# A change to a kernel

A Trainium2 kernel in raw Bass. Each change is traced through the code before it is run; then its result is given, and at the end why.

## The inputs

From the reference program:

~~~python
D_MODEL = 1024
BATCH = 1
SEQ = 256
DEPTH = 2
HEAD_DIM = 64
SWA_Q_HEADS = 8
SWA_KV_HEADS = 2
SWA_WINDOW = 128
MOBA_HEADS = 8
MOBA_BLOCK = 256
MOBA_TOPK = 3
MOBA_Q_CHUNK = 32
D_FF = 4 * D_MODEL
ROPE_THETA = 10000.0
NORM_EPS = 1e-6
NEG_INF = -1e30
SWA_Q_W = SWA_Q_HEADS * HEAD_DIM
SWA_KV_W = SWA_KV_HEADS * HEAD_DIM
MOBA_W = MOBA_HEADS * HEAD_DIM
IN_SPLITS = [SWA_Q_W, SWA_KV_W, SWA_KV_W, MOBA_W, MOBA_W, MOBA_W, D_MODEL, D_MODEL]
IN_W = int(sum(IN_SPLITS))
IN_OFFSETS = [int(o) for o in np.cumsum(IN_SPLITS)[:-1]]
_gather_bh = jax.vmap(jax.vmap(_take_blocks))
GRID_W = 64
CTX_LEN = 256
EPS = 1e-6
N_MIXERS = 3
POOL_SLOT, ATTN_SLOT, SGU_SLOT = 0, 1, 2
N_POOL_LAYERS = len(range(POOL_SLOT, DEPTH, N_MIXERS))
N_ATTN_LAYERS = len(range(ATTN_SLOT, DEPTH, N_MIXERS))
N_SGU_LAYERS = len(range(SGU_SLOT, DEPTH, N_MIXERS))
CTX_LAST_READER = max([i for i in range(DEPTH) if i % N_MIXERS == ATTN_SLOT], default=-1)
POOL_WINDOWS = (2, 4, 8, 16)
def setup_inputs(seed=0):
    out = dict(first_inputs(seed))
    for name, value in second_inputs(seed + 1).items():
        if name != "x":
            out[name + "_2"] = value
    return out
def setup_inputs(seed=0):
    import zlib
    import numpy as np
    out = dict(_drawn_inputs(seed))
    spreads = {}
    factors = {'rms_mix': 7.011,
     'q_norm_swa': 8.0,
     'k_norm_swa': 8.0,
     'q_norm_moba': 8.0,
     'k_norm_moba': 8.0,
     'swa_sinks': 8.0,
     'ctx_2': 3.568,
     'norm1_g_2': 8.0,
     'norm2_g_2': 5.165,
     'pool_b_2': 7.707,
     'pool_ls_2': 8.0,
     'attn_qg_2': 8.0,
     'attn_kg_2': 8.0,
     'moe_brg_2': 21.959,
     'moe_bre_2': 8.0}
    for name, (base, spread) in spreads.items():
        noise = np.random.default_rng([zlib.crc32(name.encode()), seed]).standard_normal(out[name].shape)
        drawn = base * np.exp(spread * noise) if base else spread * noise
        out[name] = __import__('jax').numpy.asarray(drawn.astype(out[name].dtype))
    for name, factor in factors.items():
        out[name] = (out[name] * factor).astype(out[name].dtype)
    return out
~~~

## The kernel

This version passes the check below. Parts that the changes do not touch are left out, as marked.

~~~python
from contextlib import ExitStack
from itertools import islice
import numpy as np
import concourse.bass as bass
from concourse import mybir
F32 = mybir.dt.float32
F32R = mybir.dt.float32r
I32 = mybir.dt.int32
ALU = mybir.AluOpType
ACT = mybir.ActivationFunctionType
AX = mybir.AxisListType
P = 128
D = 1024
DT = D // P
S = 256
S2 = 512
HD = 64
UC = 256
UNIT = DT * UC
RAW_SLOTS = 4
SPLIT_SLOTS = 3
ACCS = 4
# ... lines 23 to 32 left out
IN_GROUP = N_EXP // N_GROUP
TILES = (7, 5)
OVER = tuple(n - N_GROUP for n in TILES)
SLOTS = tuple(n * IN_GROUP for n in TILES)
# ... lines 37 to 53 left out
MASK_W = P + S
C_CAUSAL = C_FIXED
C_SWA = C_CAUSAL + MASK_W
C_COS2 = C_SWA + MASK_W
# ... lines 58 to 61 left out
def constants():
# ... lines 63 to 65 left out
    half = HD // 2
    for m in range(P):
        first = m % HD < half
        c[m + half if first else m - half, C_ROT1 + m] = -1 if first else 1
    quarter = HD // 4
    for m in range(P):
        first = m % half < quarter
# ... lines 73 to 104 left out
    for g in range(4):
        half_w = 1 << g
        first, past = np.clip(tok - half_w, 0, S), np.clip(tok + half_w, 0, S)
# ... lines 108 to 115 left out
    def on(self, *name):
        self.value += self.step
        assert self.values.get(name, self.value) == self.value, name
        self.values[name] = self.value
        return self.sem, self.step
    def at(self, *name):
        return self.sem, self.values.get(name, 0)
# ... lines 123 to 129 left out
        self.engine, self.seen = engine, {}
        self.dma_start = engine.dma_start
    def wait_ge(self, sem, value):
        assert value > 0
        if self.seen.get(id(sem), 0) < value:
            self.seen[id(sem)] = value
            self.engine.wait_ge(sem, value)
# ... lines 137 to 157 left out
def plain(ap):
    return ap.bitcast(F32)
# ... lines 160 to 200 left out
def loading_order():
# ... lines 202 to 222 left out
    last = iter(mods[early:])
# ... lines 224 to 240 left out
        self.acc, self.before, self.last, self.previous = {}, {}, {}, {}
# ... lines 242 to 297 left out
def build(nc, a, out):
    with ExitStack() as ctx:
        at = [-(-nc.sbuf_base // 64) * 64]
        def sb(name, shape, dt=F32, offset=None):
            size = 4 * int(np.prod(shape[1:]))
            if offset is None:
                offset = at[0]
                at[0] += -(-size // 64) * 64
                assert at[0] <= nc.sbuf_usable_end, (name, at[0], nc.sbuf_usable_end)
            return nc.alloc_sbuf_tensor_at(name, shape, dt, offset=offset), offset
        raw, _ = sb("raw", [P, RAW_SLOTS, UNIT])
        w_hi, w_hi_at = sb("w_hi", [P, SPLIT_SLOTS, DT, UC], F32R)
        w_lo, w_lo_at = sb("w_lo", [P, SPLIT_SLOTS, DT, UC], F32R)
        x, _ = sb("x", [P, DT, S2])
        h_hi2, big1 = sb("h_hi2", [P, DT, S2], F32R)
        h_lo2, _ = sb("h_lo2", [P, DT, S2], F32R)
        h_hi1, _ = sb("h_hi1", [P, DT, S], F32R, offset=big1)
        h_lo1, _ = sb("h_lo1", [P, DT, S], F32R, offset=big1 + 8192)
        att_room, _ = sb("att_room", [P, 8, D], F32, offset=big1)
        gate_tanh, _ = sb("gate_tanh", [P, 16, S], F32, offset=big1 + 16384)
        u_hi2, big2 = sb("u_hi2", [P, DT, S2], F32R)
        u_lo2, _ = sb("u_lo2", [P, DT, S2], F32R)
        u_hi1, _ = sb("u_hi1", [P, DT, S], F32R, offset=big2)
        u_lo1, _ = sb("u_lo1", [P, DT, S], F32R, offset=big2 + 8192)
        u_hiB, _ = sb("u_hiB", [P, DT, S], F32R, offset=big2 + 16384)
        u_loB, _ = sb("u_loB", [P, DT, S], F32R, offset=big2 + 24576)
        qk, _ = sb("qk", [P, 16, S], F32, offset=big2 + 16384)
        q_att, _ = sb("q_att", [P, 8, S], F32, offset=big2 + 16384)
        k_att, _ = sb("k_att", [P, 4, S2], F32, offset=big2 + 24576)
        by_token, _ = sb("by_token", [P, 4, D], F32, offset=big2)
        window_tab, _ = sb("window_tab", [P, 4, 2, S], F32, offset=big2 + 16384)
        tokens_in, _ = sb("tokens_in", [P, 2, D], F32, offset=big2)
        ctx_in, _ = sb("ctx_in", [P, 2, D], F32, offset=big1 + 16384)
        v_tok, v_tok_at = sb("v_tok", [P, 1280])
        acc, acc_at = sb("acc", [P, ACCS, D])
        tmp, tmp_at = sb("tmp", [P, 8, 512])
        gu_hi = [sb("gu_hi0", [P, DT, 512], F32R, offset=big1)[0], sb("gu_hi1", [P, DT, 512], F32R, offset=w_hi_at)[0]]
        gu_lo = [sb("gu_lo0", [P, DT, 512], F32R, offset=big1 + 16384)[0],
                 sb("gu_lo1", [P, DT, 512], F32R, offset=w_lo_at)[0]]
        dn_hi, _ = sb("dn_hi", [P, 2, D], F32R, offset=w_hi_at + 16384)
# ... lines 338 to 343 stand in the diff
        is_row, _ = sb("is_row", [P, 4, P], F32R, offset=big2 + 30720)
        told_room, _ = sb("told_room", [P, 4 * (TILES[0] + 1)], F32R, offset=big2 + 16384 + 4 * 1920)
        gate_told, _ = sb("gate_told", [P, 4, TILES[0] * IN_GROUP], F32, offset=big2 + 16384 + 4 * 1792)
        h_row, _ = sb("h_row", [P, 3, D], F32, offset=big2)
        ht_hi, _ = sb("ht_hi", [P, 2, DT, P], F32R, offset=big2 + 12288)
        ht_lo = [sb("ht_lo0", [P, DT, P], F32R, offset=big2 + 24576)[0], sb("ht_lo1", [P, DT, P], F32R, offset=big2 + 20480)[0]]
        y_row0, _ = sb("y_row0", [P, D], F32, offset=big2 + 28672)
        y_row1, _ = sb("y_row1", [P, D], F32, offset=tmp_at + 4 * 2048)
        y_row = [y_row0, y_row1]
        y_last_row, _ = sb("y_last_row", [P, D], F32, offset=big2 + 16384)
        y_tok = [h_row[:, 0], h_row[:, 1], h_row[:, 2], y_last_row[:]]
        y_hi, _ = sb("y_hi", [P, D], F32R, offset=big1)
# ... lines 356 to 372 stand in the diff
        cond, _ = sb("cond", [P, 3, DT])
        cond_t, _ = sb("cond_t", [P, 3, DT])
        sink, _ = sb("sink", [P, 16])
        stats, _ = sb("stats", [P, 16, 12])
# ... lines 377 to 382 stand in the diff
        def signal(name, step=1):
            return Signal(ctx.enter_context(nc.semaphore(name)), step)
        in_raw = [signal(f"in_raw{i}", 16) for i in range(RAW_SLOTS)]
# ... lines 386 to 388 left out
        in_masks, in_window, in_rope = (signal(n, 16) for n in ("in_masks", "in_window", "in_rope"))
# ... lines 390 to 398 left out
        multiplied, turned, summed, scored, weighed = (signal(n) for n in (
            "multiplied", "turned", "summed", "scored", "weighed"))
        w_rounded, copied, rounded, root, expd = (signal(n) for n in (
            "w_rounded", "copied", "rounded", "root", "expd"))
        w_rest, mod_v, mod_col, added, rest, shaped, stat, routed = (signal(n) for n in (
            "w_rest", "mod_v", "mod_col", "added", "rest", "shaped", "stat", "routed"))
        pooled = signal("pooled")
        signals = [*in_raw, *in_rows, *in_tokens, in_ident, in_cst, in_pos, in_small, in_masks, in_window, in_rope,
                   *stored, *in_h_row, *in_down, *in_raw_over, *in_down_over, h_kept, *y_kept, no_row, *in_y_tok, multiplied,
                   turned, summed, scored, weighed, w_rounded, copied, rounded, root, expd, w_rest, mod_v, mod_col, added, rest, shaped, stat, routed,
# ... lines 409 to 441 left out
        NORMS = {("a", 0): ([0], 0, h_hi1, h_lo1), ("m", 0): ([0], 3, h_hi1, h_lo1),
# ... lines 443 to 448 left out
        JOBS = ["kv", "k", "k", "q", "q", "q", "q", "v", "v"]
# ... lines 450 to 457 left out
        def head_rows(first, head):
            tile = head // 2
            at_ = 4 * (tile % 2) + head % 2
# ... lines 461 to 468 left out
        SPANS = (slice(0, P), slice(P, P + S))
# ... lines 470 to 488 left out
        def routing(T, over):
            views, first = {}, 0
            for name, rows_, wide in (
# ... lines 492 to 495 left out
                    ("mine4", T, 4), ("ov", 4, 1), ("low", 4, 4), ("before", 4, 1), ("upto", 4, 1), ("shift", 4, 1),
                    ("base4", T, 4), ("far", T, 4), ("row", T, 4), ("at_row", T, 4), ("pos", T, 1), ("half", T, 1),
                    ("tile", T, 1), ("line", T, 1), ("is_tile", T, 8), ("who", over, 4), ("over", over, 1),
                    ("base", over, 1), ("experts", over, 4)):
                ap = steps_room[:, first:first + rows_ * wide]
                views[name] = ap if wide == 1 else ap.rearrange("p (i c) -> p i c", c=wide)
                first += rows_ * wide
            assert first <= 1792, first
# ... lines 504 to 507 left out
        def split_before(g):
            if g <= POOL_UNIT:
                return (g - SPLIT_SLOTS,) if g >= SPLIT_SLOTS else None
            if g < QKV + 3:
# ... lines 512 to 518 stand in the diff
            if kind == "d":
                return a["moe_wd_2"][layer, e_].rearrange("(p k) c -> p k c", k=2)
            w = a["moe_wg_2"] if kind == "g" else a["moe_wu_2"]
            return w[layer, e_].rearrange("(p k) c -> p k c", k=DT)
# ... lines 523 to 527 left out
        def emptied(p):
# ... lines 529 to 533 left out
            if gone[0] == "w":
                return [(w_rounded, gone[1:]), (w_rest, (*gone[1:], 1))]
            if gone[2] == 0:
                return [(w_rounded, gone), (pooled, ("low", *gone[:2], 1))]
            return [(w_rounded, gone), (w_rest, (*gone, 1))]
# ... lines 539 to 543 left out
        def sync_program(e):
            for v, name in enumerate(("c", "c_2", "c_ctx_2")):
                src = a[name] if name == "c_ctx_2" else a[name][0]
                e.dma_start(rows[8 * v:8 * v + 8, 2, :], src.rearrange("(r c) -> r c", c=P)).then_inc(
                    *in_rows[2].on("all" if v == 2 else name))
            for p, (_, item) in enumerate(order):
# ... lines 550 to 557 left out
                if kind in ("w", "mod") or item[2] < N_EXP:
# ... lines 559 to 561 left out
                    if kind == "w":
                        dst = raw[:, slot, :].rearrange("p (k c) -> p k c", c=UC)
                        for part, (k0, k, src) in enumerate(units[item[1]]):
                            last = part == len(units[item[1]]) - 1
                            e.dma_start(dst[:, k0:k0 + k, :], src).then_inc(
                                *in_raw[slot].on(p, "all" if last else part))
                    elif kind == "mod":
                        _, layer, chunk, pair = item
                        src = mod_sources[layer][2 * pair * P:(2 * pair + 2) * P, chunk * D:(chunk + 1) * D]
                        e.dma_start(raw[:, slot, :].rearrange("p (k c) -> p k c", c=D),
                                    src.rearrange("(k p) c -> p k c", p=P)).then_inc(*in_raw[slot].on(p, "all"))
# ... lines 573 to 575 left out
                if kind == "u" and 2 <= item[2] < N_EXP + 2:
# ... lines 577 to 579 left out
                    if s >= 4:
                        e.wait_ge(*multiplied.at("d", layer, s - 4))
                    e.dma_start(dn_raw[:, s % 2], expert_source("d", layer, s - 2)).then_inc(
# ... lines 583 to 589 left out
        def tensor_program(e):
# ... lines 591 to 594 left out
            def mm(o, lhs, rhs, start, stop):
                return e.matmul(o, lhs, rhs, start=start, stop=stop, skip_group_check=True)
# ... lines 597 to 600 left out
            def sum_rows(n):
# ... lines 602 to 605 left out
                for i, key in enumerate(table.batches[n]):
                    for half in range(2):
                        at_ = 32 * (2 * i + half)
# ... lines 609 to 612 left out
            def mod_product(p, item):
                _, layer, chunk, pair = item
                src = raw[:, p % RAW_SLOTS, :].rearrange("p (k c) -> p k c", c=D)
# ... lines 616 to 619 left out
                for k in range(2):
                    for half in range(2):
                        at_ = 32 * (2 * k + half)
# ... lines 623 to 628 left out
            def leading_product(p, item):
                _, layer, chunk, pair = item
                src = raw[:, p % RAW_SLOTS, :].rearrange("p (k c) -> p k c", c=D)
                e.wait_ge(*shaped.at("lead"))
                e.wait_ge(*in_raw[p % RAW_SLOTS].at(p, "all"))
                for k in range(2):
                    for half in range(2):
                        at_ = 32 * (2 * k + half)
# ... lines 637 to 747 left out
            def first_phase(l, j):
# ... lines 749 to 759 left out
                else:
                    n = 4 if kind == "k" else 2
                    for c in range(n):
                        first = (4 - n + c) * P
# ... lines 764 to 773 left out
            def values(l, j):
                for m in ((0, 1) if JOBS[j] == "v" else (1,)):
# ... lines 776 to 778 left out
                    src = tmp[:, 2 * (j % 4) + (JOBS[j] == "kv"), S * m:S * m + S]
# ... lines 780 to 820 left out
            def attention1(l):
# ... lines 822 to 824 left out
                for k in range(10):
# ... lines 826 to 843 left out
                    if 1 <= k <= 8:
                        for h in (2 * k - 2, 2 * k - 1):
# ... lines 846 to 848 left out
                            for j, (qt, kt) in enumerate(BLOCKS):
                                first = SPANS[qt].start + kt * P
# ... lines 851 to 991 left out
            def moe(layer):
                stage = ("e", layer)
                sets = len(NORMS[stage][0])
                T, slots, h = 2 * sets, SLOTS[layer], h_all[layer]
# ... lines 996 to 1051 left out
                def gates_and_ups(s):
                    t, b, at_ = s // IN_GROUP, 2 + s % 2, s % 2
                    hh, hl = ht_hi[:, t % 2], ht_lo[t % 2]
                    claim(b)
                    e.wait_ge(*rounded.at("ht", layer, t))
                    e.wait_ge(*w_rounded.at("g", layer, s))
                    e.wait_ge(*w_rounded.at("u", layer, s))
                    for i in range(DT + 1):
                        if i < DT:
                            mm(psum[:, b, :], hh[:, i, :], gu_hi[at_][:, i, :], i == 0, False)
                        if i >= 1:
                            k = i - 1
                            e.wait_ge(*rest.at("ht", layer, t))
# ... lines 1065 to 1075 left out
                    d.then_inc(*multiplied.on("gu", layer, s))
                    freed[b] = [(shaped, ("hid", layer, s))]
                def turn_hidden(s):
# ... lines 1079 to 1083 left out
                    freed[4] = [(rest, ("ut", layer, s))]
# ... lines 1085 to 1090 left out
                    freed[7] = [(copied, ("here", layer))]
                def downs(s):
                    at_, first, last = s % 2, s % IN_GROUP == 0, s % IN_GROUP == IN_GROUP - 1
                    if first:
# ... lines 1095 to 1113 stand in the diff
                    b = Y_BANKS[t]
                    claim(b)
                    for i in range(T):
                        e.wait_ge(*in_y_tok[i].at(layer))
                        mm(psum[:, b, i * P:(i + 1) * P], y_tok[i][:, t * P:(t + 1) * P], ident, i == 0, False)
                def last_rows(t):
# ... lines 1120 to 1123 left out
                    e.wait_ge(*rest.at("y", layer, t // 4))
# ... lines 1125 to 1128 left out
                for s in range(slots):
# ... lines 1130 to 1134 left out
                turn_hidden(slots - 1)
                downs(slots - 1)
                freed[5] = [(rest, ("y", layer, 0))]
                freed[6] = [(rest, ("y", layer, 1))]
# ... lines 1139 to 1247 left out
            for k in range(10):
                if k < 8:
                    for h in (2 * k, 2 * k + 1):
                        claim(2 * (h % 2))
                        claim(2 * (h % 2) + 1)
                        e.wait_ge(*pooled.at("q2", h // 4))
# ... lines 1254 to 1282 left out
            for j in range(4):
                product(WO + j, j, S, u_hi1, u_lo1, lambda k: e.wait_ge(*rounded.at("o", 2, k)),
                        lambda k: e.wait_ge(*rest.at("o", 2, k)))
# ... lines 1286 to 1292 left out
        def scalar_program(e):
            taken = set()
            def mod_rows_out(g):
                for n in table.rows[g]:
# ... lines 1297 to 1303 left out
                    e.activation(mod_rows[0:w, :], psum[0:w, 7, :], ACT.Copy).then_inc(*copied.on("mod_rows", n))
            def feed(g, items=None):
                if g >= 1:
                    mod_rows_out(g - 1)
                for p, item in table.feeds[g] if items is None else items:
                    slot = p % RAW_SLOTS
                    if item[0] == "w":
# ... lines 1311 to 1313 left out
                        if before is not None:
                            e.wait_ge(*multiplied.at(*before))
                        e.activation(flat_unit(w_hi[:, split_slot(u)]), raw[:, slot, :], ACT.Copy).then_inc(
                            *w_rounded.on(u))
            def round_expert(kind, layer, s):
                if kind == "d":
                    e.wait_ge(*(in_down_over if s >= N_EXP else in_down)[s % 2].at(layer, s))
# ... lines 1321 to 1327 stand in the diff
                e.activation(gate_up(0, s, kind == "u"),
                             raw[:, p % RAW_SLOTS, :].rearrange("p (k c) -> p k c", c=UC), ACT.Copy).then_inc(
                    *w_rounded.on(kind, layer, s))
            def square(stage, t, n):
# ... lines 1332 to 1343 left out
            def modulate(stage, t):
                sets, chunk, hi, _ = NORMS[stage]
                for i, row in enumerate(sets):
                    c = slice(i * S, (i + 1) * S)
# ... lines 1348 to 1350 left out
                    e.activation(o, tmp[:, t % 4, c], ACT.Identity, bias=column(row, chunk, t)).then_inc(
                        *rounded.on("h", stage, t, i))
            def par_columns(block):
                e.wait_ge(*turned.at("par", block))
                n = N_ROWS[block]
                e.activation(par[:, block, 0:n], psum[:, 0, 0:n], ACT.Copy).then_inc(*copied.on("par", block))
            def features(set_, t, b):
                e.wait_ge(*turned.at("f", set_, t))
                e.activation(x[:, t, set_ * S:(set_ + 1) * S], psum[:, b, 0:S], ACT.Copy).then_inc(
                    *copied.on("f", set_, t))
            e.dma_start(cst[:, 0:P], a["consts"][:, 0:P]).then_inc(*in_ident.on("ident"))
# ... lines 1362 to 1378 left out
            def project(l, j):
                g = LAYER * l + j
                src = psum[:, j % 3, :]
                A, B, kind = 2 * (j % 4), 2 * (j % 4) + 1, JOBS[j]
                e.wait_ge(*multiplied.at(g))
                if j >= 4:
# ... lines 1385 to 1387 left out
                    e.wait_ge(*pooled.at("qk", l, before))
                if kind in ("q", "k"):
                    e.activation(tbuf(A), src, ACT.Square).then_inc(*copied.on("sq", l, j))
                if kind in ("q", "k"):
                    e.wait_ge(*copied.at("par", 3))
                    e.activation(tbuf(B), src, ACT.Copy, scale=small_gain(gain_row(l, j))).then_inc(
                        *copied.on("n", l, j))
                if kind == "kv":
                    e.activation(tmp[:, A, S:512], src[:, 0:S], ACT.Square).then_inc(*copied.on("sq", l, j))
# ... lines 1397 to 1556 left out
            e.wait_ge(*multiplied.at(POOL_UNIT))
# ... lines 1558 to 1566 left out
            def moe(layer):
                stage = ("e", layer)
                T, slots = 2 * len(NORMS[stage][0]), SLOTS[layer]
# ... lines 1570 to 1572 left out
                e.activation(logit_rows[:, 0:T * P], psum[:, 4, 0:T * P], ACT.Copy).then_inc(
                    *copied.on("logit_rows", layer))
                for i in range(T):
# ... lines 1576 to 1578 left out
                    e.activation(o, psum[:, b:b + 2, :], ACT.Copy).then_inc(*copied.on("h_row", layer, i))
# ... lines 1580 to 1584 left out
                if layer == 1:
                    e.wait_ge(*multiplied.at(WO + 3))
# ... lines 1587 to 1590 left out
                def rows_high(t):
                    e.wait_ge(*turned.at("row", layer, t))
                    e.activation(ht_hi[:, t % 2], psum[:, 0:2, :].rearrange("p b (k c) -> p (b k) c", c=P),
                                 ACT.Copy).then_inc(*rounded.on("ht", layer, t))
                def last_high():
                    e.wait_ge(*multiplied.at("d", layer, slots - 1))
                    for c in range(2):
                        e.activation(y_hi[:, c * 512:(c + 1) * 512], psum[:, 5 + c, :], ACT.Copy).then_inc(
                            *copied.on("y", layer, TILES[layer] - 1, c))
                def keep_rows(t):
                    e.wait_ge(*multiplied.at("d", layer, IN_GROUP * t + IN_GROUP - 1))
                    if t >= 2:
                        e.wait_ge(*y_kept[t % 2].at(layer, t - 2))
                    e.activation(y_row[t % 2][:], psum[:, 5:7, :].rearrange("p b c -> p (b c)"), ACT.Copy).then_inc(
# ... lines 1605 to 1609 left out
                for s in range(slots):
                    t, c = s // IN_GROUP, s % IN_GROUP
                    e.wait_ge(*multiplied.at("gu", layer, s))
# ... lines 1613 to 1616 left out
                    if s + 2 < slots:
# ... lines 1618 to 1621 left out
                    if s == 2:
                        e.wait_ge(*turned.at("here", layer))
                        e.activation(flat2(here_t[:, 0:T, :]), psum[:, 7, 0:T * P], ACT.Copy).then_inc(
                            *copied.on("here", layer))
                    round_expert("d", layer, s)
# ... lines 1627 to 1635 stand in the diff
                def store(i):
                    e.wait_ge(*turned.at("out", i))
                    e.activation(tmp[:, 2 * i:2 * i + 2, :], psum[:, 4 + 2 * i:6 + 2 * i, :], ACT.Copy).then_inc(
# ... lines 1639 to 1651 left out
            e.wait_ge(*multiplied.at(g0))
            for m in range(2):
                e.activation(tbuf(2 * m), psum[:, m, :], ACT.Square).then_inc(*copied.on("sq2k", m))
            for m in range(2):
                e.activation(tbuf(2 * m + 1), psum[:, m, :], ACT.Copy, scale=small_gain(9)).then_inc(*copied.on("n2k", m))
# ... lines 1657 to 1661 left out
            e.wait_ge(*multiplied.at(g0 + 1))
            for m in range(2):
                e.activation(tbuf(4 + m), psum[:, 2 + m, :], ACT.Copy).then_inc(*copied.on("v2", m))
            feed(g0 + 2)
            def queries2(j):
                A, B = (6, 7) if j % 2 == 0 else (4, 5)
                src = psum[:, 2 + j % 2, :]
                e.wait_ge(*multiplied.at(g0 + 2 + j))
# ... lines 1670 to 1672 left out
                elif j >= 2:
                    e.wait_ge(*pooled.at("q2", j - 2))
                e.activation(tbuf(A), src, ACT.Square).then_inc(*copied.on("sq2q", j))
                e.activation(tbuf(B), src, ACT.Copy, scale=small_gain(8)).then_inc(*copied.on("n2q", j))
# ... lines 1677 to 1681 left out
            for m in range(2):
                e.wait_ge(*turned.at("v2", m))
                e.activation(vv[:, :, m * P:(m + 1) * P], psum[:, 6 + m, :].rearrange("p (i c) -> p i c", c=P),
                             ACT.Copy).then_inc(*copied.on("v2t", m))
# ... lines 1686 to 1693 left out
            for m in range(2):
                for i in range(2):
                    e.wait_ge(*turned.at("kd2", m, i))
                    e.activation(k_att[:, 2 * m + i, :], psum[:, (0, 1, 4, 5)[2 * m + i], :], ACT.Copy).then_inc(
# ... lines 1698 to 1700 left out
            def turned2(h):
# ... lines 1702 to 1704 left out
                e.activation(att_room[:, 4 + h % 4, :], psum[:, 4:6, :].rearrange("p b c -> p (b c)"), ACT.Copy).then_inc(
# ... lines 1706 to 1737 left out
        def vector_program(e):
# ... lines 1739 to 1767 left out
            def feed(g, items=None):
                if g >= 0:
                    columns(g - 1)
                for p, item in (table.feeds[g] if items is None else items):
                    slot = p % RAW_SLOTS
                    if item[0] == "w":
                        u = item[1]
                        e.wait_ge(*w_rounded.at(u))
                        for half in range(2):
                            k = slice(half * DT // 2, (half + 1) * DT // 2)
                            part = slice(half * UNIT // 2, (half + 1) * UNIT // 2)
                            e.tensor_tensor(flat_unit(w_lo[:, split_slot(u), k]), raw[:, slot, part],
                                            plain(flat_unit(w_hi[:, split_slot(u), k])), ALU.subtract).then_inc(
                                *w_rest.on(u, half))
# ... lines 1782 to 1785 left out
                    src = raw[:, slot, :].rearrange("p (k c) -> p k c", c=D)
                    for n, (which, row) in enumerate(conditions(layer, chunk)):
                        a_buf = acc[:, table.acc[row, chunk], :]
                        for k in range(2):
                            s = cond[:, which, 2 * pair + k:2 * pair + k + 1]
                            e.wait_ge(*in_raw[slot].at(p, "all"))
                            if pair == 0 and k == 0:
# ... lines 1793 to 1795 left out
                                e.tensor_scalar(a_buf, src[:, k, :], s, None, ALU.mult).then_inc(*mod_v.on(p, n, k))
                            else:
                                if k:
                                    e.wait_ge(*mod_v.at(p, n, 0))
                                else:
                                    e.wait_ge(*mod_v.at(table.previous[p], n, 1))
# ... lines 1802 to 1818 stand in the diff
                e.reciprocal(rstd_col[:, 0:n // P], rstd_col[:, 0:n // P]).then_inc(*shaped.on("rstd", stage))
            def modulate(stage):
                sets, chunk, hi, lo = NORMS[stage]
                for t in range(DT + 1):
                    if t < DT:
                        for i, row in enumerate(sets):
                            c = slice(i * S, (i + 1) * S)
# ... lines 1826 to 1832 left out
                        if lo is None and t >= 3:
                            e.wait_ge(*rounded.at("h", stage, t - 3, len(sets) - 1))
                    if t and lo is not None:
                        for i, row in enumerate(sets):
                            c = slice(i * S, (i + 1) * S)
                            e.wait_ge(*rounded.at("h", stage, t - 1, i))
                            e.scalar_tensor_tensor(out=lo[:, t - 1, c], in0=tmp[:, (t - 1) % 4, c],
                                                   scalar=column(row, chunk, t - 1), in1=plain(hi[:, t - 1, c]),
                                                   op0=ALU.add, op1=ALU.subtract).then_inc(
                                *rest.on("h", stage, t - 1, i))
# ... lines 1843 to 1867 left out
            def angles():
# ... lines 1869 to 1878 left out
                e.tensor_tensor(w_route[:, :, :, 20:32].rearrange("p l k c -> p (l k) c"), zero, zero,
                                ALU.subtract).then_inc(*shaped.on("route_pad"))
# ... lines 1881 to 2128 left out
                then(e.tensor_tensor, v["low"], cst[:, C_LOWER:C_LOWER + 16].rearrange("p (i c) -> p i c", c=4),
                     spread(v["ov"], 1, [P, 4, 4]), ALU.mult)
                ready()
                then(e.tensor_reduce, v["before"], v["low"], AX.X, ALU.add)
# ... lines 2133 to 2145 left out
                then(e.tensor_scalar, v["half"], v["pos"], 1.0 / P, -127.0 / 256, ALU.mult, ALU.add)
# ... lines 2147 to 2223 left out
            def moe(layer):
                rows_of_sets = NORMS["e", layer][0]
                T, slots = 2 * len(rows_of_sets), SLOTS[layer]
                modulate(("e", layer))
                route(layer)
                def rows_low(t):
                    e.wait_ge(*rounded.at("ht", layer, t))
                    e.tensor_tensor(ht_lo[t % 2][:], psum[:, 0:2, :].rearrange("p b (k c) -> p (b k) c", c=P),
                                    plain(ht_hi[:, t % 2]), ALU.subtract).then_inc(*rest.on("ht", layer, t))
# ... lines 2233 to 2236 left out
                e.tensor_copy(gate_rows[:, 0:slots], psum[:, 5, 0:slots]).then_inc(*routed.on("all", layer))
                e.wait_ge(*routed.at("all", layer))
                for s in range(slots):
# ... lines 2240 to 2248 left out
                        rows_low(t + 1)
                    if s + 2 < slots:
                        split_expert("g", layer, s + 2)
# ... lines 2252 to 2259 stand in the diff
                    e.tensor_tensor(y_lo[:, half], psum[:, 5 + c, :], plain(y_hi[:, half]), ALU.subtract).then_inc(
                        *rest.on("y", layer, c))
                for t in range(DT):
# ... lines 2263 to 2266 left out
                    for i, row in enumerate(rows_of_sets):
                        c = slice(i * S, (i + 1) * S)
# ... lines 2269 to 2290 left out
            for m in range(2):
                e.wait_ge(*turned.at("rot2k", m))
                e.wait_ge(*in_rope.at("rope"))
                e.tensor_tensor(tmp[:, 2 * m, 0:S], psum[:, 4 + m, 0:S], rope_tab[:, 1, :], ALU.mult).then_inc(
# ... lines 2295 to 2340 left out
        def pool_program(e):
            def square_pair(stage, t):
# ... lines 2343 to 2346 left out
                e.tensor_tensor(o, o, tbuf(4 + (t + 1) % 4, n), ALU.add).then_inc(*pooled.on("sq", stage, t))
            def rotate(l, j):
# ... lines 2349 to 2355 left out
                e.tensor_tensor(wide(b_), wide(b_), spread(rope_tab[:, 0, :], 1, [P, m, S]), ALU.mult).then_inc(
                    *pooled.on("cos", l, j))
                e.wait_ge(*shaped.at("sin", l, j))
                e.wait_ge(*pooled.at("cos", l, j))
                e.tensor_tensor(o, b_, a_, ALU.add).then_inc(*pooled.on("qk", l, j))
            def param_rows(name, block, row, src, n):
                e.dma_start(rows[row:row + n, block, :], src.rearrange("(r c) -> r c", c=P)).then_inc(
                    *in_rows[block].on(name))
            e.dma_start(cst[:, P:C_IOTA], a["consts"][:, P:C_IOTA]).then_inc(*in_cst.on("cst"))
# ... lines 2365 to 2368 left out
            for half in range(2):
                c = slice(half * HD, (half + 1) * HD)
                for j, name in enumerate(("q_norm_swa", "k_norm_swa", "q_norm_moba", "k_norm_moba")):
                    e.dma_start(rows[2 * j:2 * j + 2, 3, c], a[name]).then_inc(*in_rows[3].on(name, half))
                for j, name in enumerate(("attn_qg_2", "attn_kg_2")):
                    e.dma_start(rows[8 + j:9 + j, 3, c], a[name]).then_inc(*in_rows[3].on(name, half))
# ... lines 2375 to 2378 left out
            e.wait_ge(*w_rounded.at(0))
            e.dma_start(pos_i, a["positions"][0].partition_broadcast(P)).then_inc(*in_pos.on("pos"))
            e.wait_ge(*w_rest.at(1, 1))
            e.dma_start(cst[:, C_IOTA:C_FIXED], a["consts"][:, C_IOTA:C_FIXED]).then_inc(*in_cst.on("all"))
            e.dma_start(masks[:].rearrange("p a c -> p (a c)"),
                        a["consts"][:, C_CAUSAL:C_CAUSAL + 2 * MASK_W]).then_inc(*in_masks.on("masks"))
            e.wait_ge(*w_rest.at(2, 1))
# ... lines 2386 to 2396 left out
            def layer(l):
# ... lines 2398 to 2409 left out
                for i in range(33):
                    if i:
                        what, g, j = mlp[i - 1]
                        if what == "down" and g == 3:
                            square_pair(nxt, 2 * j)
                        if l == 1 and (what, g, j) == ("down", 2, 3):
# ... lines 2416 to 2423 stand in the diff
            for set_ in range(2):
                part = x[:, DT // 2:, set_ * S:(set_ + 1) * S]
                e.tensor_tensor(part, part, spread(gain[:, set_, DT // 2:], 2, [P, DT // 2, S]), ALU.add).then_inc(
                    *pooled.on("x_bias", set_))
            for t in range(0, DT, 2):
                square_pair(("e", 0), t)
            for i in range(2):
                e.dma_start(y_dram[i][(TILES[i] - 1) * P:, :], a["consts"][0:1, C_ZERO:C_ZERO + D]).then_inc(*no_row.on(i))
            def moe(layer):
                T, slots = 2 * len(NORMS["e", layer][0]), SLOTS[layer]
                def split_first(kind):
                    e.wait_ge(*w_rounded.at(kind, layer, 0))
                    src = raw[:, ring_of[kind, layer, 0], :].rearrange("p (k c) -> p k c", c=UC)
                    for half in range(2):
                        k = slice(half * DT // 2, (half + 1) * DT // 2)
                        e.tensor_tensor(gate_up(1, 0, kind == "u")[:, k], src[:, k],
                                        plain(gate_up(0, 0, kind == "u")[:, k]), ALU.subtract).then_inc(
                            *pooled.on("low", kind, layer, half))
# ... lines 2442 to 2449 left out
                def gather_kept():
# ... lines 2451 to 2454 left out
                    e.wait_ge(*multiplied.at("gu", layer, slots - 5))
# ... lines 2456 to 2466 left out
                for s in range(slots):
# ... lines 2468 to 2471 left out
                    if N_EXP <= s + 1 < slots:
                        e.wait_ge(*multiplied.at("d", layer, s - 1))
                        gather_weights("d", s + 1, dn_raw[:, (s + 1) % 2].rearrange("p k c -> p (k c)"),
                                       in_down_over[(s + 1) % 2], layer, s + 1)
                    if s == slots - 3:
                        gather_kept()
                    for kind in ("g", "u"):
                        if N_EXP <= s + 4 < slots:
                            p = place_of[kind, layer, s + 4]
                            for sig, name in emptied(p):
# ... lines 2482 to 2487 stand in the diff
            def rotate_keys(m):
                b_ = tmp[:, 2 * m + 1, 0:S]
                e.wait_ge(*turned.at("rot2k", m))
                e.wait_ge(*in_rope.at("rope"))
                e.tensor_tensor(b_, b_, rope_tab[:, 0, :], ALU.mult).then_inc(*pooled.on("cos2k", m))
                e.wait_ge(*shaped.at("sin2k", m))
                e.wait_ge(*pooled.at("cos2k", m))
                e.tensor_tensor(tmp[:, 2 * m, 0:S], tmp[:, 2 * m, 0:S], b_, ALU.add).then_inc(*pooled.on("k2", m))
            def rotate_queries(j):
# ... lines 2497 to 2499 left out
                e.tensor_tensor(wide(tbuf(B)), wide(tbuf(B)), spread(rope_tab[:, 0, :], 1, [P, 2, S]),
                                ALU.mult).then_inc(*pooled.on("cos2q", j))
                e.wait_ge(*shaped.at("sin2q", j))
                e.wait_ge(*pooled.at("cos2q", j))
                e.tensor_tensor(flat2(q_att[:, 2 * j:2 * j + 2, :]), tbuf(A), tbuf(B), ALU.add).then_inc(
                    *pooled.on("q2", j))
# ... lines 2506 to 2550 left out
~~~

## The check

Each version is built for the chip and then run in the instruction-level simulator with its race detector on. The run must end, and the outputs must be finite and agree with the reference within bounds. A version can fail by a data race, a semaphore race, a deadlock, NaN or inf, wrong values, a read of memory that it has not written, or a refusal by the build. The simulator fills memory that was never written with NaN and refuses most reads of bytes that still belong to an earlier tile.

## Change 1, to the kernel above

~~~diff
--- before.py
+++ after.py
@@ -338,6 +338,7 @@
         dn_lo, _ = sb("dn_lo", [P, 2, D], F32R, offset=w_lo_at + 16384)
         lead, _ = sb("lead", [P, DT, 33], F32, offset=tmp_at + 3 * 2048)
         dn_raw, _ = sb("dn_raw", [P, 2, 2, D], F32, offset=acc_at)
+        dn_low0, _ = sb("dn_low0", [P, 2, 2, D], F32R, offset=acc_at)
         h_all = [sb("h_all0", [P, DT, S2], F32, offset=big2)[0], sb("h_all1", [P, DT, S], F32, offset=big2)[0]]
         steps_room, _ = sb("steps_room", [P, 2048], F32, offset=big2 + 16384)
         logit_rows, _ = sb("logit_rows", [P, 512], F32, offset=big2 + 28672)
@@ -356,17 +357,16 @@
         y_lo, _ = sb("y_lo", [P, D], F32R, offset=big1 + 4096)
         here, _ = sb("here", [P, 4, P], F32, offset=v_tok_at)
         here_t, _ = sb("here_t", [P, 4, P], F32R, offset=tmp_at + 3 * 2048)
-        ut_all, _ = sb("ut_all", [P, 2, P], F32, offset=tmp_at + 2 * 2048)
-        ut_hi, _ = sb("ut_hi", [P, 2, P], F32R, offset=tmp_at + 6 * 2048)
-        ut_lo, _ = sb("ut_lo", [P, 2, P], F32R, offset=tmp_at + 7 * 2048)
+        ut_hi, _ = sb("ut_hi", [P, 2, 2, P], F32R, offset=tmp_at + 6 * 2048)
+        ut_lo, _ = sb("ut_lo", [P, 2, 2, P], F32R, offset=tmp_at + 7 * 2048)
         row_at, _ = sb("row_at", [P, 4], I32)
         token_at, _ = sb("token_at", [P, TILES[0]], I32)
         over_at, _ = sb("over_at", [P, OVER[0] * IN_GROUP], I32)
         gate_rows, _ = sb("gate_rows", [P, SLOTS[0]])
         rstd_col, _ = sb("rstd_col", [P, 4])
         cst, _ = sb("cst", [P, C_FIXED])
-        masks, _ = sb("masks", [P, 2, MASK_W])
-        rope_tab, _ = sb("rope_tab", [P, 2, S])
+        masks, masks_at = sb("masks", [P, 2, MASK_W])
+        rope_tab, rope_at = sb("rope_tab", [P, 2, S])
         par, _ = sb("par", [P, 4, P])
         mod, _ = sb("mod", [P, 6, 48])
         gain, _ = sb("gain", [P, 12, DT])
@@ -377,6 +377,8 @@
         head_rstd, _ = sb("head_rstd", [P, 14, 8])
         w_route, _ = sb("w_route", [P, 2, DT, 32])
         b_route, _ = sb("b_route", [P, 2, 20])
+        dn_high0 = [[sb(f"dn_high0_{i}", [P, 512], F32R, offset=o)[0] for i, o in pair] for pair in (
+            ((0, v_tok_at + 2048), (1, tmp_at + 2 * 2048)), ((2, masks_at), (3, rope_at)))]
         h_dram = [nc.dram_tensor(f"h_rows{i}", [S2 // (i + 1), D], F32).ap() for i in range(2)]
         y_dram = [nc.dram_tensor(f"y_rows{i}", [(TILES[i] - 1) * P + 1, D], F32).ap() for i in range(2)]
         psum = ctx.enter_context(nc.psum_tensor("psum", [P, 8, 512], F32))
@@ -512,7 +514,7 @@
                 return ("gu", 0, SLOTS[0] - 1) if g < QKV + 2 else ("d", 0, SLOTS[0] - 1)
             return (g - SPLIT_SLOTS,) if g < ATT else ((QKV + 3, QKV + 4, QKV + 5, WO)[g - WO],)
         def low_of(kind, layer, s, half):
-            return pooled.at("low", kind, layer, half) if s == 0 else w_rest.at(kind, layer, s, half)
+            return pooled.at("low", kind, layer, half) if s == 0 else w_rest.at(kind, layer, s, 1)
         def gate_up(w, s, part):
             return (gu_hi, gu_lo)[w][s % 2][:, :, part * UC:(part + 1) * UC]
         def expert_source(kind, layer, e_):
@@ -1095,19 +1097,24 @@
                         claim(5)
                         claim(6)
                     e.wait_ge(*(in_down_over if s >= N_EXP else in_down)[at_].at(layer, s))
-                    e.wait_ge(*copied.at("ut", layer, s))
+                    e.wait_ge(*rounded.at("ut", layer, s))
+                    e.wait_ge(*w_rounded.at("d", layer, s, 1))
                     for c in range(2):
-                        mm(psum[:, 5 + c, :], ut_all[:, at_, :], dn_raw[:, at_, 0, c * 512:(c + 1) * 512], first, False)
-                    e.wait_ge(*w_rounded.at("d", layer, s))
-                    e.wait_ge(*rounded.at("ut", layer, s))
+                        mm(psum[:, 5 + c, :], ut_hi[:, at_, 1, :], dn_hi[:, at_, c * 512:(c + 1) * 512], first, False)
+                    e.wait_ge(*w_rounded.at("d", layer, s, 0))
                     for c in range(2):
-                        mm(psum[:, 5 + c, :], ut_hi[:, at_, :], dn_hi[:, at_, c * 512:(c + 1) * 512], False, False)
+                        mm(psum[:, 5 + c, :], ut_hi[:, at_, 0, :], dn_high0[at_][c][:], False, False)
                     e.wait_ge(*rest.at("ut", layer, s))
                     for c in range(2):
-                        mm(psum[:, 5 + c, :], ut_lo[:, at_, :], dn_hi[:, at_, c * 512:(c + 1) * 512], False, False)
+                        mm(psum[:, 5 + c, :], ut_lo[:, at_, 1, :], dn_hi[:, at_, c * 512:(c + 1) * 512], False, False)
+                    for c in range(2):
+                        mm(psum[:, 5 + c, :], ut_lo[:, at_, 0, :], dn_high0[at_][c][:], False, False)
                     e.wait_ge(*w_rest.at("d", layer, s, 1))
                     for c in range(2):
-                        d = mm(psum[:, 5 + c, :], ut_hi[:, at_, :], dn_lo[:, at_, c * 512:(c + 1) * 512], False, last)
+                        mm(psum[:, 5 + c, :], ut_hi[:, at_, 1, :], dn_lo[:, at_, c * 512:(c + 1) * 512], False, False)
+                    e.wait_ge(*w_rest.at("d", layer, s, 0))
+                    for c in range(2):
+                        d = mm(psum[:, 5 + c, :], ut_hi[:, at_, 0, :], dn_low0[:, at_, 0, c * 512:(c + 1) * 512], False, last)
                     d.then_inc(*multiplied.on("d", layer, s))
                     freed[5] = freed[6] = [(copied, ("y", layer, s // IN_GROUP))]
                 def kept_rows(t):
@@ -1321,7 +1328,10 @@
                     if s >= 2:
                         e.wait_ge(*multiplied.at("d", layer, s - 2))
                     e.activation(dn_hi[:, s % 2, :], dn_raw[:, s % 2, 1, :], ACT.Copy).then_inc(
-                        *w_rounded.on("d", layer, s))
+                        *w_rounded.on("d", layer, s, 1))
+                    for c in range(2):
+                        d = e.activation(dn_high0[s % 2][c][:], dn_raw[:, s % 2, 0, c * 512:(c + 1) * 512], ACT.Copy)
+                    d.then_inc(*w_rounded.on("d", layer, s, 0))
                     return
                 p = place_of[kind, layer, s]
                 e.wait_ge(*(in_raw_over if s >= N_EXP else in_raw)[p % RAW_SLOTS].at(p, "all"))
@@ -1627,9 +1637,8 @@
                     e.wait_ge(*turned.at("hid", layer, s))
                     if s >= 2:
                         e.wait_ge(*multiplied.at("d", layer, s - 2))
-                    e.activation(ut_all[:, s % 2, :], psum[:, 4, 0:P], ACT.Copy).then_inc(*copied.on("ut", layer, s))
-                    e.activation(ut_hi[:, s % 2, :], psum[:, 4, P:2 * P], ACT.Copy).then_inc(
-                        *rounded.on("ut", layer, s))
+                    e.activation(ut_hi[:, s % 2], psum[:, 4, 0:2 * P].rearrange("p (k c) -> p k c", c=P), ACT.Copy
+                                 ).then_inc(*rounded.on("ut", layer, s))
                 last_high()
                 if layer == 0:
                     feed(QKV - 1)
@@ -1802,17 +1811,14 @@
                                 e.scalar_tensor_tensor(out=a_buf, in0=src[:, k, :], scalar=s, in1=a_buf, op0=ALU.mult,
                                                        op1=ALU.add).then_inc(*mod_v.on(p, n, k))
             def split_expert(kind, layer, s):
-                e.wait_ge(*w_rounded.at(kind, layer, s))
                 if kind == "d":
+                    e.wait_ge(*w_rounded.at("d", layer, s, 1))
                     e.tensor_tensor(dn_lo[:, s % 2, :], dn_raw[:, s % 2, 1, :], plain(dn_hi[:, s % 2, :]),
                                     ALU.subtract).then_inc(*w_rest.on("d", layer, s, 1))
                     return
                 src = raw[:, ring_of[kind, layer, s], :].rearrange("p (k c) -> p k c", c=UC)
-                for half in range(2):
-                    k = slice(half * DT // 2, (half + 1) * DT // 2)
-                    e.tensor_tensor(gate_up(1, s, kind == "u")[:, k], src[:, k],
-                                    plain(gate_up(0, s, kind == "u")[:, k]), ALU.subtract).then_inc(
-                        *w_rest.on(kind, layer, s, half))
+                e.tensor_tensor(gate_up(1, s, kind == "u"), src, plain(gate_up(0, s, kind == "u")), ALU.subtract).then_inc(
+                    *w_rest.on(kind, layer, s, 1))
             def norm_scale(stage):
                 n = S * len(NORMS[stage][0])
                 e.wait_ge(*root.at("norm", stage))
@@ -2252,8 +2258,13 @@
                         split_expert("u", layer, s + 2)
                     split_expert("d", layer, s)
                     e.wait_ge(*rounded.at("ut", layer, s))
-                    e.tensor_tensor(ut_lo[:, s % 2, :], psum[:, 4, P:2 * P], plain(ut_hi[:, s % 2, :]),
-                                    ALU.subtract).then_inc(*rest.on("ut", layer, s))
+                    e.tensor_tensor(ut_lo[:, s % 2], psum[:, 4, 0:2 * P].rearrange("p (k c) -> p k c", c=P),
+                                    plain(ut_hi[:, s % 2]), ALU.subtract).then_inc(*rest.on("ut", layer, s))
+                    for c in range(2):
+                        half = dn_low0[:, s % 2, 0, c * 512:(c + 1) * 512]
+                        d = e.tensor_tensor(half, dn_raw[:, s % 2, 0, c * 512:(c + 1) * 512],
+                                            plain(dn_high0[s % 2][c][:]), ALU.subtract)
+                    d.then_inc(*w_rest.on("d", layer, s, 0))
                 for c in range(2):
                     half = slice(c * 512, (c + 1) * 512)
                     e.wait_ge(*copied.at("y", layer, TILES[layer] - 1, c))
@@ -2416,8 +2427,6 @@
                             e.wait_ge(*multiplied.at(g0 + 25 + i - 1))
                             e.dma_start(window_tab[:].rearrange("p g i n -> p (g i n)"),
                                         a["consts"][:, C_POOL:C_POOL + 2048]).then_inc(*in_window.on("window"))
-                            e.dma_start(rope_tab[:].rearrange("p a c -> p (a c)"),
-                                        a["consts"][:, C_COS2:C_COS2 + 512]).then_inc(*in_rope.on("rope"))
             layer(0)
             layer(1)
             e.wait_ge(*shaped.at("ls_bias", 1))
@@ -2482,6 +2491,9 @@
                                 e.wait_ge(*sig.at(*name))
                             gather_weights(kind, s + 4, raw[:, p % RAW_SLOTS, :], in_raw_over[p % RAW_SLOTS], p, "all")
                 if layer == 0:
+                    e.wait_ge(*multiplied.at("d", 0, slots - 1))
+                    e.dma_start(rope_tab[:].rearrange("p a c -> p (a c)"),
+                                a["consts"][:, C_COS2:C_COS2 + 512]).then_inc(*in_rope.on("rope"))
                     for t in range(0, DT, 2):
                         square_pair(("q", 0), t)
             moe(0)
~~~

### Trace

1. Inventory of the diff, in its order.
- `dn_low0` [P,2,2,D] F32R is a second name for the bytes of `dn_raw` at `acc_at`.
- `ut_all` goes. `ut_hi` and `ut_lo` grow to [P,2,2,P] at tmp slots 6 and 7. `masks_at` and `rope_at` are kept.
- `dn_high0` is four [P,512] F32R buffers: `v_tok_at + 2048`, tmp slot 2, `masks_at`, `rope_at`.
- `low_of` returns the `w_rest` name with a final 1 for s > 0.
- `downs` takes eight split products per c pair set, and new waits on `w_rounded` and `w_rest` with final 0 or 1.
- `round_expert("d")` gains two activations into `dn_high0`.
- The scalar loop makes one `ut_hi` copy from `psum[:, 4, 0:2P]`.
- `split_expert` makes one subtraction for "g"/"u", and its leading wait changes.
- The vector loop widens `ut_lo` and adds the `dn_low0` subtractions.
- The `rope_tab` load moves from layer 1 to the end of `moe(0)` on the pool queue.

2. Sizes. `ut_hi` is 2·2·128·4 = 2048 bytes, exactly one tmp slot; `ut_lo` likewise in slot 7. `y_row1` takes slots 4 and 5, `here_t` slot 3 (4·128·4 = 2048). `dn_high0[0][1]` in slot 2 takes the bytes of the removed `ut_all`. `here` occupies `v_tok_at` to +2048, so `dn_high0[0][0]` at +2048 to +4096 misses it and fits the 5120 bytes of `v_tok`. `masks` has 2·384·4 = 3072 bytes and `rope_tab` 2048, so both 2048-byte buffers fit. No room is added to the allocator.

3. Do the two names of the `acc_at` bytes clash? For s = 0, the scalar engine reads `dn_raw[:, 0, 1]`, then `dn_raw[:, 0, 0, :]` in two halves. The vector engine writes `dn_low0[:, 0, 0, ...]` over the half it reads, element on element. That write comes after `e.wait_ge(*rounded.at("ut", layer, s))`. The increment for "ut" is on a scalar activation issued after `round_expert("d", layer, s)`. The Trainium skill (PSUM page) calls the ScalarE queue strict FIFO and puts engine-attached increments at completion; it does not separately state for ScalarE that an unsignalled earlier activation has completed. That is stated outright for matmuls only. The ordering here therefore rests on in-order execution and is plausible, not a proved closure.

4. Reload of those bytes. The sync queue waits `multiplied.at("d", layer, s - 4)` before loading expert s-2 into `dn_raw[:, s % 2]`. At s = 4, expert 2 goes into slot 0 after `downs(0)`. `downs(0)` itself waits `w_rounded` 1 and 0 and `w_rest` 1 and 0, so the scalar and vector reads and the last matmul on `dn_low0` are covered. For overflow slots the pool waits `multiplied.at("d", layer, s - 1)` before filling slot (s+1)%2, whose last user is s-1. This closes.

5. Increment order against waits for "d". The scalar engine posts (d,s,1), then (d,s,0); the tensor queue waits in that order. The vector engine posts (d,s,1) in `split_expert`, then (d,s,0) at the end of the trip; the tensor queue waits the same way. Neither depends on `downs(s)`, and `turn_hidden(s)` comes earlier. No cycle.

6. PSUM bank 4. The scalar copy reads 0:256 and posts `rounded` "ut". The vector subtraction waits for that, reads the same bank, and posts `rest` "ut", which is what `freed[4]` demands. Two readers never overlap. The vector instruction has one PSUM input and one SBUF input, which is legal.

7. Product algebra. k = 1 has hi·hi, lo·hi, hi·lo through `ut_*[:, at_, 1]`, `dn_hi` and `dn_lo`. k = 0 has the same through index 0, `dn_high0[at_][c]` and `dn_low0`. The first write per bank is the one with `first`, the last with `last`. The sums are complete.

8. Now "g" and "u" in `split_expert`. Before, the first line for every kind was `e.wait_ge(*w_rounded.at(kind, layer, s))`. It is removed. The new wait sits inside `if kind == "d":` and names only "d". What remains for "g" is `e.tensor_tensor(gate_up(1, s, kind == "u"), src, plain(gate_up(0, s, kind == "u")), ALU.subtract)`. It reads `gu_hi[s % 2]`, written by the scalar activation in `round_expert`, and `raw`, written by a DMA. Is there another order?

9. Middle trip, s = 5. The vector engine runs `split_expert("g", layer, 7)`, reading `gu_hi[1][:, :, 0:256]` and the raw slot of (g, layer, 7). The last printed cross-engine wait of trip 4 is `rounded.at("ut", layer, 4)`. In the scalar stream that increment follows the rounding of slot 6 and precedes all of trip 5, where slot 7 is rounded under `if s + 2 < slots`. It therefore cannot cover slot 7. `in_raw` is waited by the scalar queue, not by this vector instruction.

10. Could `rows_low(t + 1)` cover it? It waits `rounded.at("ht", layer, t)` and runs once per tile of `IN_GROUP` slots, not every trip, so it could not cover every trip. Lines 2240 to 2248 are left out, as are the scalar lines 1613 to 1616 and 1618 to 1621. The printed dependencies give no edge from the rounding of s+2 to the split of s+2. The later wait `w_rounded.at("d", layer, s, 1)` in `split_expert("d", layer, s)` does follow that rounding, but it is issued after both subtractions, one call too late.

11. Last such trip, s = slots - 3: slot slots-1 has the same shape. In the other direction, the tensor queue waits `w_rounded` for "g" and "u" itself, but that orders only the matmuls. `w_rest` may be posted from `gu_hi` bytes still holding slot s, so the low part would be wrong too. Slot 0 is safe: `split_first` on the pool queue keeps its own `w_rounded` wait.

12. The `emptied` waits use `w_rest` with 1, still posted; half 0 of "g"/"u" has no printed reader, since `low_of` was changed. This closes.

13. `rope_tab`. The load now waits `multiplied.at("d", 0, slots - 1)`, after the last matmul on `dn_high0[1][1]`. The readers `rotate_keys` and vector "rot2k" wait `in_rope.at("rope")`. `masks` is lost after `moe(0)`; the printed second attention shows no mask read, and the rest is left out.

14. Weighing. The new aliases and the moved load close on printed lines except for the mild in-order assumption in step 3. The fault of steps 8 to 11 recurs on nearly every slot of `moe(0)`: a vector read of `gu_hi` and `raw` that no printed line orders after the scalar write and the DMA. Wrong low parts would follow, but the race detector should meet the unordered pair first. The forecast is a data race between the scalar rounding of "g"/"u" and the vector subtraction.

Verdict before the run: it fails with a data race (chance of passing: 6 in 100).

### Result

The version failed with a data race.

~~~text
RaceCondition: Single-core race (core 0)
READ(raw_49) without proper synchronization with prior op WRITE(raw_49) that updates in_raw3 to 832, but this READ only waited on in_raw3 >= 816. The prior op is SDMA packets on HWDGE queue of SP (qSPDynamicHW) engines 0,1,2,3,4,5,6,7,8,9,10,11,12,13,14,15 (#212 on engine 0).
Prior Instruction I-653 :  SP DMACopy wait:S[pooled]>=56 out=[dt.float32@raw_49_set+6144:[[8192, 128], [1, 2048]]] in=[dt.float32@in_moe_wg_2_set+524288:[[2048, 128], [1, 2048]]] queue=qSPDynamicHW mode=Copy oob_is_err=True cce_op=AluOpType.bypass single_packet=False ant_dge_precooked=True  update:S[in_raw3]+=16
Current Instruction I-16010 : DVE TensorTensor out=[dt.float32r@gu_lo0_77_set:[[4096, 128], [512, 8], [1, 256]]] in=[dt.float32@raw_49_set+6144:[[8192, 128], [1, 2048]], dt.float32@gu_hi0_75_set:[[4096, 128], [512, 8], [1, 256]]] op=AluOpType.subtract  update:S[w_rest]++1
~~~

## Trying a fix

Step 8 found it. `split_expert("g", 0, 2)` in trip s = 0 reads raw slot 3 (offset 6144) and `gu_hi0`; `in_raw3` reaches 832, but only 816 is ordered. The `dn_low0` subtraction likewise lacks a direct wait for `w_rounded` ("d", layer, s, 0), and gets one.

~~~diff
--- before.py
+++ after.py
@@ -1817,4 +1817,5 @@
                                     ALU.subtract).then_inc(*w_rest.on("d", layer, s, 1))
                     return
+                e.wait_ge(*w_rounded.at(kind, layer, s))
                 src = raw[:, ring_of[kind, layer, s], :].rearrange("p (k c) -> p k c", c=UC)
                 e.tensor_tensor(gate_up(1, s, kind == "u"), src, plain(gate_up(0, s, kind == "u")), ALU.subtract).then_inc(
@@ -2261,4 +2262,5 @@
                     e.tensor_tensor(ut_lo[:, s % 2], psum[:, 4, 0:2 * P].rearrange("p (k c) -> p k c", c=P),
                                     plain(ut_hi[:, s % 2]), ALU.subtract).then_inc(*rest.on("ut", layer, s))
+                    e.wait_ge(*w_rounded.at("d", layer, s, 0))
                     for c in range(2):
                         half = dn_low0[:, s % 2, 0, c * 512:(c + 1) * 512]
~~~

The restored wait orders the scalar rounding, and through its own wait the load into `raw`, before the vector subtraction. The second wait covers both halves of `dn_high0` before `dn_low0` overwrites `dn_raw`. Neither can deadlock, because the scalar queue posts both counts without needing the waiting subtraction. What stays open is the reuse of `v_tok`, `masks` and `rope_tab` against readers in left-out lines; the trace found no clash in the printed ones. Chance of passing: 84 in 100.

The patched version passed the check.

The run confirms that both waits together pass; it was not made on a chip. The first wait cures the fault and restores the order from before the change, at the cost of nothing that the change set out to do. The second was not tested alone: `rounded` "ut" is posted later on the same scalar queue and is already waited for, so it mostly makes that order explicit. The wider copies and single subtraction stay.

## Why change 1 failed

Engines run independently and synchronize only through semaphores, as the Trainium skill's architecture page says. Before the change, the shared first wait of `split_expert` ordered "g" and "u" by transitivity: the scalar queue waits on `in_raw`, copies `raw` into `gu_hi`, then posts `w_rounded`. One wait thus covered both the DMA and the rounding. A chip could otherwise subtract before either has finished, leaving wrong low parts; how often is not run.

The trace in hindsight. The forecast of a data race was right. Steps 8 to 11 decided it. The trace expected the scalar rounding pair to be met first; the message names the other pair that step 8 had listed, the DMA into `raw`.

Step 1 is false in "eight split products": `downs` has six loops over c, so six products per column half and twelve matmuls.

Step 3's doubt is narrower in the patched version, where the vector queue waits directly for `w_rounded` ("d", layer, s, 0). That increment sits on the second of the two activations, so the first still rests on the scalar queue's order; the skill's FIFO wording supports it for a chip, and the run reported no race.

Step 10 rested partly on left-out lines; the message confirms that none of them supplied the order for the read that it names, the one for ("g", 0, 2). Step 13 left later `masks` readers to unseen lines; the passing run shows no failure there.

To carry over. When a shared wait at the head of a helper is moved into one branch, check every other branch for the order it gave, including the DMA order carried by another engine's signal.
